# Gated linear attention layer followed by a differential attention layer

A Trainium2 kernel in Tile, and a series of changes to it. Each change is traced through the code, then its result is given.

The kernel runs a four-head gated linear attention layer and then an eight-head differential attention layer over 16 meta tokens and 512 real ones. Weights arrive by DMA and are split into high and low parts; TensorE forms the large projections from three partial products per pair, in plain units or in seven-product units. Weaver holds these projections as generators, and `W.fill`, `W.finish` and `W.defer` decide where between the attention steps their instructions are emitted. ScalarE and VectorE empty the PSUM tiles of tags ps (four slots) and bx, bv and by, and the SBUF pools hold one to five slots per tag. Semaphores and slot waits follow from the tracked accesses to each tile.

## The inputs

The reference program's inputs, by name, type and shape:

~~~text
x: float32 [1, 512, 1024]
meta: float32 [16, 1024]
g_norm: float32 [2, 1024]
gla_w_in: float32 [1, 1024, 6160]
gla_w_gate_up: float32 [1, 16, 1024]
gla_b_gate: float32 [1, 1024]
gla_gnorm: float32 [1, 2048]
gla_w_out: float32 [1, 2048, 1024]
diff_w_in: float32 [1, 1024, 8192]
diff_lam: float32 [1, 4, 128]
diff_gnorm: float32 [1, 256]
diff_w_out: float32 [1, 2048, 1024]
rel_bias: float32 [32, 8]
g_final: float32 [1024]
~~~

## The kernel

This version passes the check below. Parts that the changes do not touch are left out, as marked.

~~~python
import math
from collections import deque
from contextlib import ExitStack
import numpy as np
import concourse.bass as bass
import concourse.tile as tile
from concourse import mybir
from concourse._compat import with_exitstack
F32 = mybir.dt.float32
F32R = mybir.dt.float32r
I32 = mybir.dt.int32
AF = mybir.ActivationFunctionType
ALU = mybir.AluOpType
AX = mybir.AxisListType
PSUM = bass.MemoryType.PSUM
P = 128
D = 1024
NM = 16
M3 = 96
NR = 512
L = NM + NR
DI = 2048
KT = D // P
HT = L // 2
G_HEADS, G_HK, G_HV = 4, 256, 512
D_HEADS = 8
RANK = 16
EPS = 1e-6
LAM_INIT = 0.8 - 0.6 * math.exp(-0.3)
NEG = -1.0e30
TAU = 16.0
DECAY_LIMIT = -60.0 * TAU
NBUCK = 32
TLEN = 656
MASKS = ("diag", 1, 2, 4, 8, 16, 32, 64)
PASSES = [(k, 0, q) for k in range(4) for q in range(2)] + [(k, 1, 0) for k in range(4)]
def shape_constants():
# ... lines 38 to 47 left out
    short[:, NM] = g < NM
    short[:, NM + 1] = g >= NM
    hot = np.zeros((NBUCK + 1, TLEN), np.float32)
    for t in range(TLEN):
# ... lines 52 to 54 left out
        elif n < 16:
            hot[n, t] = 1.0
        else:
            large = 16 + int(math.log(n / 16.0) / math.log(8.0) * 16 + 1e-9)
            hot[min(large, NBUCK - 1), t] = 1.0
    return {"ident": ident, "tri": tri, "levels": np.stack(levels), "hot": hot, "short": short}
class Weaver:
    def __init__(self):
        self.queue, self.late, self.left, self.stop = deque(), [], 0.0, None
    def add(self, gen, us=0.0):
        self.queue.append(gen)
        self.left += us
        return gen
    def following(self):
        return self.queue[1] if len(self.queue) > 1 else None
    def defer(self, us, fn):
        self.late.append([us, fn])
    def spent(self, us):
        for d in self.late:
            d[0] -= us
        while self.late and self.late[0][0] <= 0:
            self.late.pop(0)[1]()
    def fill(self, us):
        while us > 0 and self.queue and self.queue[0] is not self.stop:
            try:
                c = next(self.queue[0])
            except StopIteration:
                self.queue.popleft()
                continue
            us -= c
            self.left -= c
            self.spent(c)
    def finish(self, gen=None):
        while self.queue and self.queue[0] is not self.stop and (gen is None or gen in self.queue):
            self.fill(0.1)
    def settle(self):
        while self.late:
            if self.queue and self.queue[0] is not self.stop:
                self.fill(0.1)
            else:
                self.late.pop(0)[1]()
class Part:
    def __init__(self, kind, fn):
        self.kind, self.fn, self.t, self.made = kind, fn, None, False
class Weights:
    def __init__(self, load, room):
        self.load, self.room = load, dict(room)
        self.jobs, self.fifo, self.held = deque(), deque(), 0
    def want(self, key, parts):
        self.jobs.append([key, None, parts])
        return parts
    def want_in_order(self, key, parts):
        self.fifo.extend(self.want(key, parts))
# ... lines 108 to 125 left out
    def pump(self):
        self.fetch()
        while not self.held and self.make_one():
            pass
    def use(self, p):
        if not p.made:
            self.pump()
        return p.t
    def done(self, p):
        self.room[p.kind] += 1
        self.pump()
    def take(self):
        p = self.fifo.popleft()
        self.use(p)
        return p
@with_exitstack
def trunk(ctx, tc, x, meta, g_norm, gla_w_in, gla_w_gate_up, gla_b_gate, gla_gnorm, gla_w_out,
# ... lines 143 to 151 left out
    cp = ctx.enter_context(tc.tile_pool(name="cp", bufs=1))
    wp = ctx.enter_context(tc.tile_pool(name="wp", bufs=2))
    dp = ctx.enter_context(tc.tile_pool(name="dp", bufs=2, space=bass.MemoryType.DRAM))
    ps_pool = ctx.enter_context(tc.tile_pool(name="ps", bufs=4, space=PSUM))
    pb_pool = ctx.enter_context(tc.tile_pool(name="pb", bufs=1, space=PSUM))
    xp = ctx.enter_context(tc.tile_pool(name="xp", bufs=1))
    kp = ctx.enter_context(tc.tile_pool(name="kp", bufs=1))
    uid = [0]
    def T(p, shape, dt, tag, **kw):
        uid[0] += 1
        return p.tile(shape, dt, tag=tag, name=f"{tag}_{uid[0]}", **kw)
    def pb_tile(tag):
        return T(pb_pool, [P, 512], F32, tag, bufs=2 if tag == "bx" else 1)
    turns = [0]
    def pb_pair():
        turns[0] += 1
        return [pb_tile(tag) for tag in (("bx", "bx") if turns[0] % 2 else ("bv", "by"))]
    def ps_tile():
        return T(ps_pool, [P, 512], F32, "ps")
    def by_halves(t):
        return t.rearrange("p (n c) -> p n c", n=2)
    def h2(t):
        return t.rearrange("p (a b) -> p a b", a=2)
    def urgent(fn):
        def run(*a, **kw):
            with tc.high_priority(offset=100):
                return fn(*a, **kw)
        return run
    def split(hi, lo, src, scale=None):
        if scale is None:
            act.activation(hi, src, AF.Copy)
            dve.tensor_tensor(lo, src, hi.bitcast(F32), op=ALU.subtract)
        else:
            act.activation(hi, src, AF.Copy, scale=scale)
            dve.scalar_tensor_tensor(lo, src, scale, hi.bitcast(F32), op0=ALU.mult, op1=ALU.subtract)
    def load_w(w, r0, nk, c0):
        ncol = 2048 // nk
        t = T(wp, [P, nk, ncol], F32, "raw")
        sp.dma_start(t, w[r0:r0 + nk * P, c0:c0 + ncol].rearrange("(k p) c -> p k c", p=P))
        return t
    def load_blocks(w, c0):
        t = T(wp, [P, 4, 512], F32, "raw")
        for i in range(2):
# ... lines 195 to 197 left out
    def load(key):
        return load_w(*key) if len(key) == 4 else load_blocks(*key)
    def w_pair(shape):
        return [T(wp, shape, F32R, tag) for tag in ("wh", "wl")]
    def split_w(raw, ca):
# ... lines 203 to 206 left out
    W = Weaver()
    ws = Weights(lambda *key: load(key), {"pair": 2, "sum": 1, "a11": 1, "a12": 1, "a22": 1})
    def halves_of(c):
        return [Part("pair", lambda raw, ca=ca: split_w(raw, ca)) for ca in (0, c)]
    def block_pair(src):
        wh, wl = w_pair([P, 2, 512])
        split(wh, wl, src)
        return [[t[:, i, :] for t in (wh, wl)] for i in range(2)]
    def want_unit(w, c0):
        def single(tag, b):
            def fn(raw):
                t = [T(wp, [P, 512], F32R, tag + part, bufs=1) for part in "hl"]
                split(*t, raw[:, b, :])
                return t
            return Part(tag, fn)
        def add(o, a, b):
            dve.tensor_tensor(o, a, b, op=ALU.add)
        def sums(raw):
            t = T(wp, [P, 2, 512], F32, "sum", bufs=1)
            add(t[:, 1, :], raw[:, 2, :], raw[:, 3, :])
            add(t[:, 0, :], t[:, 1, :], raw[:, 0, :])
            add(raw[:, 2, :], raw[:, 2, :], raw[:, 0, :])
            return t
        def outer(raw):
            add(raw[:, 1, :], raw[:, 1, :], su.t[:, 0, :])
            ws.room["sum"] += 1
            return block_pair(raw[:, 1:3, :])
        a11, a12, a22 = single("a11", 0), single("a12", 1), single("a22", 3)
        su = Part("sum", sums)
        s21 = Part("pair", lambda raw: block_pair(su.t))
        s43 = Part("pair", outer)
        ws.want((w, c0), [a11, su, s21, a12, s43, a22])
        return a11, a12, a22, s21, s43
    def want_plain(w, c0):
        return ws.want((w, c0), [Part("pair", lambda raw: block_pair(raw[:, 0::3, :])),
                                 Part("pair", lambda raw: block_pair(raw[:, 1:3, :]))])
    def mm3(ps, a, b, first=True, last=True, **kw):
        pairs = ((a[0], b[0]), (a[0], b[1]), (a[1], b[0]))
        for n, (l, r) in enumerate(pairs):
            pe.matmul(ps, l, r, start=first and n == 0, stop=last and n == 2, **kw)
    def split3(dst, src, lo, scale=None):
        kw = {} if scale is None else {"scale": scale}
        hi = dst[:32].bitcast(F32)
        act.activation(dst[:32], src, AF.Copy, **kw)
        act.activation(dst[96 - lo:128 - lo], src, AF.Copy, **kw)
        if scale is None:
            dve.tensor_tensor(dst[lo:lo + 32], src, hi, op=ALU.subtract)
        else:
            dve.scalar_tensor_tensor(dst[lo:lo + 32], src, scale, hi, op0=ALU.mult, op1=ALU.subtract)
    def project(w, xs, n0, nn, banks, ks=range(KT)):
        (wh, wl), (xh, xl) = w.t, xs
        nk = wh.shape[1]
# ... lines 259 to 265 left out
        if ks[-1] == nk - 1:
            ws.done(w)
    def product(bank, w, x, first=True):
        for i, (k, p, q) in enumerate(PASSES):
            pe.matmul(bank[:, :x[q].shape[2]], w[p][:, k * P:(k + 1) * P], x[q][:, k, :], start=first and i == 0,
# ... lines 271 to 273 left out
    class Unit:
        def __init__(self, u, X, sc, dst, tail):
            self.u, self.X, self.sc, self.dst, self.tail = u, X, sc, dst, tail
            self.n = X["b11"][0].shape[2]
            self.freed = None
            self.bx, self.gen, self.tags = None, self.run(), ("bx", "by")
        def __next__(self):
            return next(self.gen)
        @urgent
        def partial(self):
            t = T(up[0], [P, HT], F32, "u", bufs=3)[:, :self.n]
            act.activation(t, self.bx[:, :self.n], AF.Copy, scale=self.sc)
            return t
        def first(self):
            a11 = self.u[0]
            w = ws.use(a11)
# ... lines 290 to 293 left out
        def run(self):
# ... lines 295 to 301 left out
            def add(i, n, bank, t, sign):
                if not out:
                    out.extend(o if isinstance(o, list) else [o[:, :self.n], o[:, self.n:]] for o in self.dst())
                o, bank = out[i][n], bank[:, :self.n]
                if sign < 0:
                    dve.scalar_tensor_tensor(o, bank, -sc, t, op0=ALU.mult, op1=ALU.subtract)
                elif sc == 1.0:
                    dve.tensor_tensor(o, bank, t, op=ALU.add)
                else:
                    dve.scalar_tensor_tensor(o, bank, sc, t, op0=ALU.mult, op1=ALU.add)
# ... lines 312 to 322 left out
            def p5():
                self.bv = pb_tile("bv")
                yield from product(self.bv, ws.use(s21)[1], X["t1"])
            def p6():
                yield from product(self.bx, ws.use(s21)[0], X["t2"], False)
                self.u2 = self.partial()
# ... lines 329 to 355 left out
            if nxt:
                yield from nxt.first()
            if not self.freed:
                yield from p4()
            yield from p3()
    def rstd_of(dst, ss, n, np_=P, eps=EPS):
        dve.tensor_scalar(dst, ss, 1.0 / n, eps, op0=ALU.mult, op1=ALU.add)
        pool.tensor_tensor(dst, dst, mhalf[:np_, :dst.shape[1]], op=ALU.pow)
    BLK = [(0, NM)] + [(NM + P * b, P) for b in range(4)]
    class Head:
        pass
    def x_parts(i, pool=xp):
        t = T(pool, [P, 2, 4, HT], F32R, f"x{i}", bufs=1)
        return [t[:, j] for j in range(2)]
    X = {n: x_parts(i) for i, n in enumerate(("b11", "b21", "b22", "t1", "t2", "t4"))}
    b_all = T(kp, [P, KT, L], F32, "keep")
    hp = ctx.enter_context(tc.tile_pool(name="hp", bufs=1))
    gctx = ctx.enter_context(ExitStack())
    hT = T(hp, [P, KT, L], F32, "hT")
    gp = gctx.enter_context(tc.tile_pool(name="gp", bufs=1))
    tp = gctx.enter_context(tc.tile_pool(name="tp", bufs=5))
    up = [gctx.enter_context(tc.tile_pool(name="up", bufs=3))]
    def tmp():
        return T(tp, [P, L], F32, "t")
    ones = cp.tile([P, P], F32, name="ones")
    dve.memset(ones, 1.0)
    one1 = ones[:, 0:1]
    mhalf = cp.tile([P, 8], F32, name="mhalf")
    dve.memset(mhalf, -0.5)
    warm = ps_tile()
    def warm_up(n):
        for _ in range(n):
            pe.matmul(warm[:, :P], ones, ones, start=True, stop=True)
    warm_up(10)
    ident = cp.tile([P, P], F32, name="ident")
    sp.dma_start(ident, c_ident)
    xt = []
    grows = T(gp, [16, P], F32, "vm0")
# ... lines 394 to 413 left out
    tri = cp.tile([P, P], F32, name="tri")
    sp.dma_start(tri, c_tri)
    short = cp.tile([32, NM + 2], F32, name="short")
    sp.dma_start(short, c_short)
    gn_sb = cp.tile([P, 16], F32, name="gn_sb")
    sp.dma_start(gn_sb, g_gn.rearrange("(k p) -> p k", p=P))
    dg_sb = cp.tile([P, 2], F32, name="dg_sb")
    sp.dma_start(dg_sb, d_gn.rearrange("(k p) -> p k", p=P))
    lv = cp.tile([P, 4], F32, name="lv")
# ... lines 423 to 433 left out
    def squares(b):
        sq = z2[:, 0, :]
        n = BLK[b][1]
        act.activation(sq[:n], xt[b][:n], AF.Square, accum_out=sums0[:n, b:b + 1])
    def factor(b):
        n = BLK[b][1]
        rstd_of(sums0[:n, 5 + b:6 + b], sums0[:n, b:b + 1], D, n)
# ... lines 441 to 451 left out
    def raw_copy(b, i, eng):
# ... lines 453 to 456 left out
        else:
            dve.tensor_copy(o, pt)
    def turned(b, ks):
        for k in ks:
            pe.transpose(pts[k][:, (b - 1) * P:b * P], yt[k // 4][:, b - 1, k % 4 * P:(k % 4 + 1) * P], ident)
# ... lines 462 to 491 left out
    g_sb = cp.tile([P, 2, KT], F32, name="g_sb")
# ... lines 493 to 545 left out
    def q_gla_qk(hd, s):
# ... lines 547 to 557 left out
        for j, (u, sc, sign) in enumerate(((us[0], 1.0 / 16.0, 1.0), (us[1], 1.0, -1.0))):
            def dst(j=j):
                t = T(gp, [P, 2, L], F32, ("qs", "ks")[j])
                setattr(s, ("qs", "ks")[j], t)
                return [t[:, i, :] for i in range(2)]
            if hd:
                @urgent
                def tail(i, j=j, sign=sign):
                    d = getattr(s, ("qs", "ks")[j])[:, i, :]
                    dve.tensor_tensor(d, d, factor_of(i, sign), op=ALU.mult)
                gens.append(W.add(Unit(u, X, sc, dst, tail)))
            else:
                es = []
                @urgent
                def evac(i, banks, j=j, sc=sc, sign=sign, dst=dst, es=es):
                    if i == 0:
                        dst()
                        es.append(factor_of(0, sign))
                        if j:
                            es.append(factor_of(1, sign, T(gp, [P, L], F32, "kd")))
                    elif j == 0:
                        es.append(factor_of(1, sign))
                    o, e = getattr(s, ("qs", "ks")[j])[:, i, :], es[i]
                    for n, bank in enumerate(banks):
                        cs = slice(n * HT, (n + 1) * HT)
                        dve.scalar_tensor_tensor(o[:, cs], bank[:, :HT], sc, e[:, cs],
                                                 op0=ALU.mult, op1=ALU.mult)
                gens.append(W.add(plain_unit(u, evac)))
        return gens
    def to_tokens(vt, blocks, short_cols):
        pt, pm = ps_tile(), ps_tile()[:32, :P]
        for b, (t0, n) in enumerate(blocks[1:]):
            pe.transpose(pt[:, b * P:(b + 1) * P], vt[:, t0:t0 + n], ident)
        pe.transpose(pm, short_cols, ident)
        return pt, pm
    def plain_unit(u, evac):
        (a11, a22), (a12, a21) = [ws.use(h) for h in u]
        for i, (wa, wb) in enumerate(((a11, a12), (a21, a22))):
            banks = pb_pair()
            for j, (w, xs) in enumerate(((wa, (X["b11"], b12)), (wb, (X["b21"], X["b22"])))):
                for n, (k, p, q) in enumerate(PASSES):
                    for bank, x in zip(banks, xs):
                        pe.matmul(bank[:, :HT], w[p][:, k * P:(k + 1) * P], x[q][:, k, :],
                                  start=j == n == 0, stop=j == 1 and n == len(PASSES) - 1)
                    if n % 3 == 2:
                        yield 0.66
            evac(i, banks)
        for h in u:
            ws.done(h)
    def q_gla_v(hd, s):
        us = [want_unit(g_w_in, 2048 + 512 * hd + c) for c in (0, 256)] if hd else v_first
        def turned_back(m, vt):
            def post():
                pt, pm = to_tokens(vt, BLK, vt[:, :32])
                cs = slice(m * P, (m + 1) * P)
                split(s.v[0][:, :, cs], s.v[1][:, :, cs], pt.rearrange("p (b c) -> p b c", b=4))
                split3(s.vm[:, cs], pm, 32, short[:, NM:NM + 1])
            W.defer(2.4, post)
        gens = []
        for h, u in enumerate(us):
            vts = []
            def dst(h=h, vts=vts):
                if h == 0:
                    s.vm = T(gp, [M3, 512], F32R, "vm0")
                    s.v = [T(gp, [P, 4, 512], F32R, f"v{i}") for i in range(2)]
                vts.extend([tmp(), tmp()])
                return vts
            if hd:
                gens.append(W.add(Unit(u, X, 1.0, dst, lambda i, h=h, vts=vts: turned_back(2 * h + i, vts[i]))))
            else:
                def evac(i, banks, h=h, vts=vts, dst=dst):
                    if i == 0:
                        dst()
                    for n, bank in enumerate(banks):
                        act.activation(vts[i][:, n * HT:(n + 1) * HT], bank[:, :HT], AF.Copy)
                    turned_back(2 * h + i, vts[i])
                gens.append(W.add(plain_unit(u, evac)))
        return gens[0]
    def gla_gate(hd, s, m, src):
        e = tmp()
        act.activation(e, src, AF.Tanh, scale=0.5)
        act.activation(src, src, AF.Copy, scale=gn_sb[:, 4 * hd + m:4 * hd + m + 1])
        dve.scalar_tensor_tensor(s.z[:, m, :], e, 1.0, src, op0=ALU.add, op1=ALU.mult)
    def q_gla_z(hd, s, half, raw=False):
        u = want_unit(g_w_in, 4096 + 512 * hd + 256 * half)
        ds = []
        def dst():
            if half == 0:
                s.z = T(gp, [P, 4, L], F32, "z")
            ds.extend([s.z[:, 2 * half + i, :] for i in range(2)] if raw else [tmp(), tmp()])
            return ds
        def tail(i):
            if not raw:
                gla_gate(hd, s, 2 * half + i, ds[i])
# ... lines 652 to 655 left out
    def q_gla_out(hd, s, sink=None):
        for i in range(2):
            ws.want_in_order((g_w_out, 512 * hd, 4, 512 * i), halves_of(256))
        def gen():
            turns[0] = 0
            for c in range(4):
                h = ws.take()
                for mm in range(2):
                    m = 2 * c + mm
                    banks = pb_pair()
                    for n, (k, q, p) in enumerate(PASSES):
                        for i in range(2):
                            pe.matmul(banks[i][:, :HT], h.t[p][:, k, mm * P:(mm + 1) * P], s.y[q][k][:, i * HT:(i + 1) * HT],
                                      start=n == 0, stop=n == len(PASSES) - 1)
                        if n % 3 == 2:
                            yield 0.68
                    if mm:
                        ws.done(h)
                    for i in range(2):
                        hh = hT[:, m, i * HT:(i + 1) * HT]
                        dve.tensor_tensor(hh, hh, banks[i][:, :HT], op=ALU.add)
                    if sink is not None:
                        sink(m)
        return W.add(gen())
# ... lines 680 to 682 left out
    for k in range(KT):
        for n in range(2):
            for i, x in enumerate((X["b11"], b12) if k < 4 else (X["b21"], X["b22"])):
                pe.matmul(pgs[i][:112, :HT], glr[:, k, :], x[n][:, k % 4, :],
                          start=k == 0 and n == 0, stop=k == KT - 1 and n == 1)
        if k >= 3:
            W.fill(0.6)
    gh = T(gp, [P, L], F32R, "a0")
    for i, pg in enumerate(pgs):
        cs = slice(i * HT, (i + 1) * HT)
        act.activation(gs[0:RANK, cs], pg[0:RANK, :HT], AF.Copy)
        dve.tensor_copy(gs[64:64 + RANK, cs], pg[64:64 + RANK, :HT])
        dve.tensor_copy(gs[96:96 + RANK, cs], pg[96:96 + RANK, :HT])
        act.activation(gh[32:32 + RANK, cs], pg[32:32 + RANK, :HT], AF.Copy)
        dve.tensor_tensor(gs[32:32 + RANK, cs], pg[32:32 + RANK, :HT], gh[32:32 + RANK, cs].bitcast(F32), op=ALU.subtract)
    ordered.close()
    wur = T(gp, [P, D], F32R, "z")
    act.activation(wur, wup, AF.Copy)
    dve.tensor_tensor(wur[64:96], wup[64:96], wur[64:96].bitcast(F32), op=ALU.subtract)
    carry = T(gp, [P, L], F32, "c0")
    dve.memset(carry, 1.0)
    dve.memset(carry[:, NM::P], 0.0)
    for b in (0, 3, 4):
        raw_turn(b)
        raw_copy(b, 0, dve)
        raw_copy(b, 1, act)
    @urgent
    def decay(k):
        e = tmp()
        pus = [ps_tile()[:, :HT] for _ in range(2)]
        for i, pu in enumerate(pus):
            pe.matmul(pu, wur[:, k * P:(k + 1) * P], gs[:, i * HT:(i + 1) * HT], start=True, stop=True)
            act.activation(e[:, i * HT:(i + 1) * HT], pu, AF.Abs)
        act.activation(e, e, AF.Exp, scale=-1.0)
# ... lines 717 to 743 left out
    lam = cp.tile([P, 1], F32, name="lam")
    dgs = cp.tile([P, 2], F32, name="dgs")
# ... lines 746 to 767 left out
    def steep_scores(hd):
# ... lines 769 to 774 left out
        for i in range(2):
# ... lines 776 to 799 left out
            for lv, half in enumerate(MASKS):
                mk = T(tp, [P, P], F32, "mk", bufs=1)
                sp.dma_start(mk, c_levels[lv])
                for t0, n, nb in ((0, NM, 1), (NM, NR, 4)):
# ... lines 804 to 824 left out
                    dve.tensor_tensor(r[:c, :n].rearrange("p (b c) -> p b c", b=nb),
                                      ps[:c, :n].rearrange("p (b c) -> p b c", b=nb),
                                      mk[:c, :c].unsqueeze(1).to_broadcast([c, nb, c]), op=ALU.mult)
                    dve.tensor_tensor(acc[:c, t0:t0 + n], acc[:c, t0:t0 + n], r[:c, :n], op=ALU.add)
        sp.dma_start(steep_dr[hd][0], acc)
        sp.dma_start(steep_dr[hd][1], kd)
    @urgent
    def gla_scores(hd, s):
        s.a = [T(gp, [P, NR], F32R, f"a{i}") for i in range(2)]
        s.kd = T(gp, [P, 2, 400], F32, "kd")
        for i in range(2):
            dve.tensor_scalar(s.kd[:, i, :NM], s.ks[:, i, :NM], eL[:, 2 * hd + i, 0:1], None, op0=ALU.mult)
            dve.tensor_tensor(s.kd[:, i, NM:].rearrange("p (b c) -> p b c", b=3),
                              s.ks[:, i, NM:400].rearrange("p (b c) -> p b c", b=3),
                              eL[:, 2 * hd + i, 1:4].unsqueeze(2).to_broadcast([P, 3, P]), op=ALU.mult)
        sp.dma_start(s.kd, steep_dr[hd][1], cond=steep > 0, cond_hint=False)
        s.am = T(gp, [M3, NM], F32R, "am")
        pm = ps_tile()[:, :NM]
        for i in range(2):
            pe.matmul(pm, s.ks[:, i, :P], s.qs[:, i, :NM], start=i == 0, stop=i == 1)
        pm = pm[:32]
        r = tmp()
        dve.tensor_tensor(r[:32, :NM], pm, short[:, :NM], op=ALU.mult)
        ps = ps_tile()
        for b in range(4):
            cs = slice(NM + b * P, NM + (b + 1) * P)
            for i in range(2):
                pe.matmul(ps[:, b * P:(b + 1) * P], s.ks[:, i, cs], s.qs[:, i, cs], start=i == 0, stop=i == 1)
        dve.tensor_tensor(r[:, NM:].rearrange("p (b c) -> p b c", b=4), ps.rearrange("p (b c) -> p b c", b=4),
                          tri.unsqueeze(1).to_broadcast([P, 4, P]), op=ALU.mult)
        sp.dma_start(r, steep_dr[hd][0], cond=steep > 0, cond_hint=False)
        split3(s.am, r[:32, :NM], 64)
        split(s.a[0], s.a[1], r[:, NM:])
    @urgent
    def gla_cross(hd, s, b):
        t0, n = BLK[b]
        ps, w = ps_tile(), (b - 1) * P
        pm = ps[:32, 384:]
        for j in range(b):
            c0 = BLK[j][0]
            o = ps[:, (j - 1) * P:j * P] if j else ps[:, 384:]
            kc = slice(c0, c0 + P)
            for i in range(2):
                pe.matmul(o, s.kd[:, i, kc], s.qs[:, i, t0:t0 + n], start=i == 0, stop=i == 1)
        if b < 4:
            for i in range(2):
                kd = s.kd[:, i, :t0]
                dve.tensor_scalar(kd, kd, eL[:, 2 * hd + i, b:b + 1], None, op0=ALU.mult)
        cs = slice((b - 1) * P, b * P)
        split3(s.cm[:, cs], pm, 64)
        if b > 1:
            cs = slice(w * (b - 2) // 2, w * b // 2)
            split(s.c[0][:, cs], s.c[1][:, cs], ps[:, :w])
    def gla_ready(hd, s):
        s.cm = T(gp, [M3, 4 * P], F32R, "cm")
        s.c = [T(gp, [P, 6 * P], F32R, f"c{i}") for i in range(2)]
        for b in range(1, 5):
            gla_cross(hd, s, b)
            W.fill(1.5)
    def gla_blocks(hd, s, fill, last):
        s.y = None
        def val(b):
            return [t[:, b - 1, :] for t in s.v]
        @urgent
        def output(b):
            t0, n = BLK[b]
            po = ps_tile()
            if b == 0:
                pe.matmul(po[:NM], s.am, s.vm, start=True, stop=True)
            else:
                mm3(po, [t[:, t0 - NM:t0 - NM + P] for t in s.a], val(b), True, False)
                for j in range(1, b):
                    c0 = ((b - 1) * (b - 2) // 2 + j - 1) * P
                    mm3(po, [t[:, c0:c0 + P] for t in s.c], val(j), False, False)
                pe.matmul(po, s.cm[:, (b - 1) * P:b * P], s.vm, start=False, stop=True)
            on = tmp()[:, :512]
            st = T(tp, [P, 2], F32, "st")
            act.activation(on[:n], po[:n], AF.Square, accum_out=st[:n, 0:1])
            rstd_of(st[:n, 1:2], st[:n, 0:1], G_HV, n)
            act.activation(on[:n], po[:n], AF.Copy, scale=st[:n, 1:2])
            return on
        def take_y():
            if not last:
                y = [T(gp, [P, 4, L], F32R, f"y{i}") for i in range(2)]
                return [[t[:, m, :] for m in range(4)] for t in y], [(0, 4, y[0], y[1])]
            qk = [T(gp, [P, 2, L], F32R, tag) for tag in ("qs", "ks")]
            hi = [qk[m // 2][:, m % 2:m % 2 + 1, :] for m in range(4)]
            lo = [T(gp, [P, 1, L], F32R, "kd"), T(tp, [P, 1, L], F32R, "t"),
                  T(gp, [P, 1, L], F32R, "vm0"), T(wp, [P, 1, L], F32R, "sum", bufs=1)]
            return [[t[:, 0, :] for t in hi], [t[:, 0, :] for t in lo]], [(m, m + 1, hi[m], lo[m]) for m in range(4)]
        @urgent
        def rows(b, on):
            t0, n = BLK[b]
            if b == 0:
                s.y, s.groups = take_y()
            pt = ps_tile()
            for m in range(4):
                pe.transpose(pt[:, m * n:(m + 1) * n], on[:n, m * P:(m + 1) * P], ident[:n, :n])
            y = tmp()[:, :512].rearrange("p (m c) -> p m c", m=4)
            dve.tensor_tensor(y[:, :, :n], pt[:, :4 * n].rearrange("p (m c) -> p m c", m=4),
                              s.z[:, :, t0:t0 + n], op=ALU.mult)
            for m0, m1, hi, lo in s.groups:
                split(hi[:, :, t0:t0 + n], lo[:, :, t0:t0 + n], y[:, m0:m1, :n])
        prev = None
        for b in range(5):
            W.fill(fill[0] if b else 0.6)
            if prev is not None:
                rows(b - 1, prev)
            prev = output(b)
            W.fill(fill[1])
        W.fill(2.0)
        rows(4, prev)
    W.fill(2.4)
    pf = ps_tile()
    pe.matmul(pf[0:1, 0:1], fl[:, 1:2], one1, start=True, stop=True)
    dve.tensor_copy(fi, pf[0:1, 0:1])
    W.fill(1.5)
    steep = nc.values_load(fi[0:1, 0:1], min_val=0, max_val=P)
    with tc.If(steep > 0, label="steep"):
        sp.dma_start(hT_dr, hT)
        for hd in range(G_HEADS):
            steep_scores(hd)
        sp.dma_start(hT, hT_dr)
    W.finish(first[-1])
    token_sums(5)
    W.settle()
    for hd in range(G_HEADS):
# ... lines 952 to 968 left out
        if hd == 0:
            hot = T(gp, [P, TLEN], F32, "kd")
            sp.dma_start(hot[:NBUCK + 1], c_hot)
        W.finish()
        W.settle()
        if hd == 0:
            for m in range(4):
                gla_gate(0, s, m, h2(s.z[:, m, :]))
        if hd == 0:
            q_gla_qk(1, heads[1])
        W.stop = None
        if last:
            q_gla_out(hd - 1, heads[hd - 1])
        else:
            W.stop = q_gla_v(hd + 1, heads[hd + 1])
        gla_blocks(hd, s, (1.2, 1.2) if last else (1.9, 1.6), last)
        W.finish()
        W.stop = None
    homes = [T(gp, [P, n, L], F32R, tag) for tag, n in (("y0", 4), ("y1", 4), ("v0", 3), ("v1", 3), ("c0", 1), ("c1", 1))]
    xs2 = [t[:, k, :] for t in homes for k in range(t.shape[1])]
    xs2 = [xs2[:KT], xs2[KT:]]
    hacc = T(kp, [P, 4, D], F32, "keep")
    sums = T(kp, [P, 5], F32, "sums")
    dve.memset(sums, 1.0)
    bd = Head()
    @urgent
    def squares2(m):
        sq = tmp()
# ... lines 997 to 1001 left out
    def boundary(m):
        urgent(split)(xs2[0][m], xs2[1][m], hT[:, m, :], scale=g_sb[:, 1, m:m + 1])
        if m >= 4:
            squares2(m)
        def post():
            if m == 0:
                bd.pm = ps_tile()
            pt = ps_tile()
            for b in range(4):
                pe.transpose(pt[:, b * P:(b + 1) * P], hT[:, m, NM + b * P:NM + (b + 1) * P], ident)
            if m < 4:
                pe.transpose(bd.pm[:NM, m * P:(m + 1) * P], hT[:, m, :NM], ident)
            act.activation(hacc[:, :, m * P:(m + 1) * P], pt.rearrange("p (b c) -> p b c", b=4), AF.Copy)
            if m == 3:
                for b in range(5):
                    n = BLK[b][1]
                    t = hacc[:, b - 1, :512] if b else bd.pm[:NM, :]
                    act.activation(tmp()[:n, :512], t, AF.Square, accum_out=sums[:n, b:b + 1])
# ... lines 1020 to 1049 left out
    def halved(t):
        return t.rearrange("p k (n c) -> p k n c", n=2)
    def tokens_and_meta(t):
        return (slice(8, HT), halved(t[:, :, NM:])), (slice(0, 8), halved(t[:, :, :NM]))
# ... lines 1054 to 1060 left out
    def want_diff(c):
        ws.want_in_order((d_w_in, 0, KT, c), halves_of(P))
# ... lines 1063 to 1087 left out
    ep = ctx.enter_context(tc.tile_pool(name="ep", bufs=2))
    up[0] = ep
    B = bd.B
    X = {f"b{i + 1}{n + 1}": [t[:, :, n * HT:(n + 1) * HT] for t in B[i]] for i in range(2) for n in range(2)}
    xs2 = [[B[k // 4][j][:, k % 4, :] for k in range(KT)] for j in range(2)]
    real2 = [[by_halves(t)[:, :, 8:] for t in xs] for xs in xs2]
    def real(X):
        return {n: [t[:, :, 8:] for t in x] for n, x in X.items()}
    def token_sums2(n):
        def blocks():
            return zip(*[tokens_and_meta(hT[:, 4 * i:4 * i + 4, :]) for i in range(2)])
        def sums(name, scale=None):
# ... lines 1100 to 1102 left out
        def add(o, a, b, op):
            for (_, h1), (_, h2) in blocks():
                dve.tensor_tensor(*[(h1, h2)[i][:, :, j] for i, j in (o, a, b)], op=op)
# ... lines 1106 to 1131 left out
    RBLK = [(NR, NM)] + [(NR - P * (j + 1), P) for j in range(4)]
    HBLK = [(None, NM)] + [(t0 + (NM if t0 >= 256 else 0), P) for t0, _ in RBLK[1:]]
    @urgent
    def gate(s, m, zt):
        if s.z is None:
            s.z = T(ep, [P, 2, NR], F32, "z")
        act.activation(s.z[:, m, :], zt, AF.Tanh, scale=0.5)
        act.activation(zt, zt, AF.Copy, scale=dgs[:, m:m + 1])
        dve.scalar_tensor_tensor(s.z[:, m, :], s.z[:, m, :], 1.0, zt, op0=ALU.add, op1=ALU.mult)
    def tok_tile():
        return T(ep, [P, 2 * (256 + NM)], F32, "t", bufs=3)
    def backwards(t):
        return [by_halves(t)[:, 1 - n, HT - 1::-1] for n in range(2)]
    def v_tiles(s):
        s.v = [T(ep, [P, 4, 256], F32R, f"v{i}") for i in range(2)]
        s.vm = T(ep, [M3, 256], F32R, "vm")
    def turned_back2(s, m, vt, first=False):
        if not first:
            urgent(dve.tensor_copy)(vt[:, HT:HT + 8], vt[:, 2 * HT:2 * HT + 8])
        @urgent
        def post():
            end = L if first else 272
            pt, pm = to_tokens(vt, RBLK if first else HBLK, vt[:, end - 32:end])
            cs = slice(m * P, (m + 1) * P)
            split3(s.vm[:, cs], pm, 32, short[:, NM + 1:NM + 2])
            split(s.v[0][:, :, cs], s.v[1][:, :, cs], pt.rearrange("p (b c) -> p b c", b=4))
        W.defer(2.2 if s is not heads[-1] else 1.4, post)
    def q_diff_z(hd, s):
        zts = []
        def dst():
            zts.extend([tok_tile()[:, :NR], tok_tile()[:, :NR]])
            return zts
        return W.add(Unit(want_unit(d_w_in, 3 * DI + 256 * hd), Xr, 1.0, dst, lambda i: gate(s, i, zts[i])), 8.9)
    def q_diff_v(hd, s):
        vts = []
        def dst():
            v_tiles(s)
            vts.extend([tok_tile(), tok_tile()])
            return [backwards(vt) for vt in vts]
        return W.add(Unit(want_unit(d_w_in, 2 * DI + 256 * hd), X, 1.0, dst, lambda i: turned_back2(s, i, vts[i])), 9.2)
    def q_diff_k(hd, s):
        kts = []
        def dst():
            assert not hd or heads[hd - 1].scored
            s.k = [T(ep, [P, 2, L], F32R, f"k{i}", bufs=1) for i in range(2)]
            kts.extend([tok_tile(), tok_tile()])
            return [backwards(kt) for kt in kts]
# ... lines 1179 to 1206 left out
    def diff_steps(hd, s, ys):
        @urgent
        def scores(b):
# ... lines 1210 to 1215 left out
            for m in range(2):
                p = T(ep, [P, L], F32, "p", bufs=3)
                for c0, c1 in ([(0, nk)] if nk <= 512 else [(0, HT), (HT, L)]):
# ... lines 1219 to 1221 left out
                    dve.tensor_tensor_reduce(p[:, c0:c1], ps[:, :c1 - c0], s.T[:, c0:c1], op0=ALU.add, op1=ALU.min, scale=1.0,
                                             scalar=st[:, m:m + 1] if c0 else 1.0e38, accum_out=st[:, m:m + 1])
                act.activation(p[:, :nk], p[:, :nk], AF.Exp, scale=-1.0, bias=st[:, m:m + 1], accum_out=st[:, 2 + m:3 + m])
                r.p.append(p[:, :nk])
            dve.reciprocal(st[:, 5:6], st[:, 3:4])
            dve.scalar_tensor_tensor(st[:, 5:6], st[:, 5:6], lam, st[:, 2:3], op0=ALU.mult, op1=ALU.mult)
            dve.scalar_tensor_tensor(r.p[0], r.p[1], st[:, 5:6], r.p[0], op0=ALU.mult, op1=ALU.subtract)
            return r
        @urgent
        def turn(r):
            b, a = r.b, r.p[0]
            pt, pm = ps_tile(), ps_tile()
            for j in range(b + 1):
                pe.transpose(pt[:, j * P:(j + 1) * P], a[:, j * P:(j + 1) * P], ident)
            pe.transpose(pm[:32, :P], a[:, r.nk - 32:r.nk], ident)
            r.am = T(ep, [M3, P], F32R, "am")
            r.aT = [T(ep, [P, 512], F32R, f"aT{i}") for i in range(2)]
            w = (b + 1) * P
            split(r.aT[0][:, :w], r.aT[1][:, :w], pt[:, :w])
            split3(r.am, pm[:32, :P], 64)
        @urgent
        def values(r):
            b = r.b
            ps = ps_tile()
            po = ps[:, :256]
            for j in range(b + 1):
                mm3(po, [r.aT[i][:, j * P:(j + 1) * P] for i in range(2)],
                    [s.v[i][:, b - j, :] for i in range(2)], j == 0, False)
            pe.matmul(po, r.am, s.vm, start=False, stop=True)
            r.on = T(ep, [P, 257], F32, "on")
            ms = r.st[:, 6:7]
            act.activation(ps[:, 256:257], r.st[:, 2:3], AF.Copy, scale=16.0 * math.sqrt(EPS))
# ... lines 1254 to 1257 left out
        @urgent
        def rows(r):
            pt = ps_tile()
            for m in range(2):
                pe.transpose(pt[:, m * P:(m + 1) * P], r.on[:, m * P:(m + 1) * P], ident)
            y = T(ep, [P, 2, P], F32, "yt")
            cs = slice(r.ta, r.ta + P)
            dve.tensor_tensor(y, pt[:, :256].rearrange("p (m c) -> p m c", m=2), s.z[:, :, cs], op=ALU.mult)
            split(ys[hd][0][:, :, cs], ys[hd][1][:, :, cs], y)
        R = {}
        def A(b):
            R[b] = scores(b)
# ... lines 1270 to 1309 left out
        def finish(i, cs):
            hc = hacc[:, b, cs]
            dve.tensor_tensor(hc, hc, ps[i], op=ALU.add)
            act.activation(o[:, cs], hc, AF.Square, accum_out=st[:, i:i + 1])
# ... lines 1314 to 1339 left out
    for m in range(2):
        turned_back2(s, m, v0[:, m, :], True)
    ws.room["sum"] += 1
    s.T = bias_tile(0)
    q_diff_q(0, s)
    W.fill(2.5)
    for i in range(5):
        W.defer(0.5 + 4.0 * i, lambda i=i: token_sums2(i))
    projs, keys = [q_diff_k(0, s)], [None]
    yt = T(hp, [P, 2, 2, 2, NR], F32R, "hT")
    ys, gates, values = [], [None], [None]
    for hd in range(D_HEADS):
        last = hd == D_HEADS - 1
        s = heads[hd]
        W.finish(projs[hd])
        W.settle()
        s.scored = False
        out2 = None
        keep = {D_HEADS - 1: 0.0, D_HEADS - 2: 22.0}.get(hd, 3.0)
        if hd in (2, 4, 6):
            out2 = q_diff_out2(hd - 2, ys[hd - 2:hd])
        if not last:
            n = heads[hd + 1]
            late = hd == D_HEADS - 2
            if not late:
                gates.append(q_diff_z(hd + 1, n))
                values.append(q_diff_v(hd + 1, n))
            W.stop = q_diff_k(hd + 1, n)
            projs.append(q_diff_q(hd + 1, n))
            if late:
                values.append(q_diff_v(hd + 1, n))
                gates.append(q_diff_z(hd + 1, n))
        if hd == D_HEADS - 2:
            ws.room["none"] = 0
            wt = want_last(hd)
            def freed():
                ws.room["none"] += 2
                ws.pump()
            gates[-1].freed = freed
        (A, B, C, E), o = diff_steps(hd, s, ys), (3, 2, 1, 0)
        steps = [(A, 0), (A, 1), (B, 0), (A, 2), (C, 0), (B, 1), (E, 0), (A, 3), (C, 1), (B, 2), (E, 1), (C, 2), (B, 3),
                 (E, 2), (C, 3), (E, 3)]
        steps = [(f, o[i]) for f, i in steps]
        share = {A: 1.5, B: 1.1, C: 1.1, E: 0.5}
        if last:
            steps = steps[:6]
        W.fill(3.0)
        for n, (f, b) in enumerate(steps):
            if last and n == 4:
                if values[hd] in W.queue:
                    W.finish(values[hd])
                W.settle()
                W.fill(2.0)
            if n == 5 and gates[hd] in W.queue:
                W.finish(gates[hd])
            if last and n == 5:
                gfin = T(xp, [P, D], F32, "x0", bufs=1)
                sp.dma_start(gfin, g_final.partition_broadcast(P))
            if n == 5:
                if out2 in W.queue:
                    W.finish(out2)
                ys.append([yt[:, hd % 2, i] for i in range(2)])
            f(b)
            if f is A and b == 0:
                s.scored, W.stop = True, None
                if not last:
                    heads[hd + 1].T = bias_tile(hd + 1)
            W.fill(max((W.left - keep) * share[f] / sum(share[g] for g, _ in steps[n:]),
                       (4.0 if hd % 2 == 0 else 3.0) if n == len(steps) - 2 else 2.4 if f is C else 0.0))
    W.finish()
# ... lines 1410 to 1434 left out
_INS = ["x", "meta", "g_norm", "gla_w_in", "gla_w_gate_up", "gla_b_gate", "gla_gnorm", "gla_w_out",
        "diff_w_in", "diff_lam", "diff_gnorm", "diff_w_out", "rel_bias", "g_final"]
def build(shapes):
    import concourse.bacc as bacc
    nc = bacc.Bacc("TRN2", target_bir_lowering=False, num_devices=1, dynamic_dma_scratch_size=512)
    args = [nc.dram_tensor(f"in_{n}_dram", shp, F32, kind="ExternalInput").ap() for n, shp in shapes]
    args.append(nc.dram_tensor("out_0_dram", (1, NR, D), F32, kind="ExternalOutput").ap())
# ... lines 1442 to 1444 left out
def arrays_of(inputs):
    arrays = {n: np.ascontiguousarray(inputs[n]) for n in _INS}
    arrays.update(shape_constants())
    return arrays
# ... lines 1449 to 1455 left out
~~~

## The check

Each version is built for the chip and then run in the instruction-level simulator with its race detector on. The run must end, and the outputs must be finite and agree with the reference within bounds. A version can fail by a data race (a PSUM bank conflict among them), a semaphore race, a deadlock, NaN or inf, wrong values, a read of memory that it has not written, or a refusal by the build. The simulator fills memory that was never written with NaN and refuses most reads of bytes that still belong to an earlier tile. Tile gives a tile its slot at its first write; tiles of one tag take their slots in the order in which the code first writes them, while other ready work may be reordered; a deadlock over slots is found when the kernel is built.

## Change 1, to the kernel above

~~~diff
--- before.py
+++ after.py
@@ -839,10 +839,9 @@
                               eL[:, 2 * hd + i, 1:4].unsqueeze(2).to_broadcast([P, 3, P]), op=ALU.mult)
         sp.dma_start(s.kd, steep_dr[hd][1], cond=steep > 0, cond_hint=False)
         s.am = T(gp, [M3, NM], F32R, "am")
-        pm = ps_tile()[:, :NM]
+        pm = ps_tile()[:32, :NM]
         for i in range(2):
-            pe.matmul(pm, s.ks[:, i, :P], s.qs[:, i, :NM], start=i == 0, stop=i == 1)
-        pm = pm[:32]
+            pe.matmul(pm, s.ks[:, i, :32], s.qs[:, i, :NM], start=i == 0, stop=i == 1)
         r = tmp()
         dve.tensor_tensor(r[:32, :NM], pm, short[:, :NM], op=ALU.mult)
         ps = ps_tile()
@@ -862,8 +861,7 @@
         pm = ps[:32, 384:]
         for j in range(b):
             c0 = BLK[j][0]
-            o = ps[:, (j - 1) * P:j * P] if j else ps[:, 384:]
-            kc = slice(c0, c0 + P)
+            o, kc = (ps[:, (j - 1) * P:j * P], slice(c0, c0 + P)) if j else (pm, slice(0, 32))
             for i in range(2):
                 pe.matmul(o, s.kd[:, i, kc], s.qs[:, i, t0:t0 + n], start=i == 0, stop=i == 1)
         if b < 4:
~~~

The change narrows the stationary operand to 32 columns in the pm matmul of gla_scores and in the j == 0 matmul of gla_cross, so each writes 32 partitions. Two things are to be checked: whether split3 and the mask multiply read pm only where it is now written, and whether each accumulation group in the shared bank of ps is complete before another group's start.

In `gla_scores` the operands `s.ks[:, i, :32]` and `s.qs[:, i, :NM]` write 32 partitions by 16 columns, and the mask multiply reads `pm` against `short[:, :NM]`, the same shape. In `gla_cross`, `j == 0` writes `pm`, which is `ps[:32, 384:]`, with n = 128 columns; `split3(s.cm[:, cs], pm, 64)` reads exactly those 32 by 128 words. `split` reads `ps[:, :w]` with w = (b - 1) * 128, and j = 1 to b - 1 still write these columns on all 128 partitions.

A ps tile is 512 fp32 words, one 2 KiB bank: columns 0 to 383 serve j = 1 to 3, and 384 to 511 serve j = 0. The inner loop issues `start=i == 0` and `stop=i == 1` before j advances. The Trainium skill's page "PSUM — Partial Sum Buffer" says that a start clears written-bits over the bank and the quadrants written, not data. So the start of j = 1 clears bits of a sum that is already complete, and no later matmul addresses its columns.

Verdict: it passes the check.

Result: the version passed the check.

## Change 2, to the kernel above

~~~diff
--- before.py
+++ after.py
@@ -586,9 +586,9 @@
         return gens
     def to_tokens(vt, blocks, short_cols):
         pt, pm = ps_tile(), ps_tile()[:32, :P]
+        pe.transpose(pm, short_cols, ident)
         for b, (t0, n) in enumerate(blocks[1:]):
             pe.transpose(pt[:, b * P:(b + 1) * P], vt[:, t0:t0 + n], ident)
-        pe.transpose(pm, short_cols, ident)
         return pt, pm
     def plain_unit(u, evac):
         (a11, a22), (a12, a21) = [ws.use(h) for h in u]
@@ -612,7 +612,7 @@
                 cs = slice(m * P, (m + 1) * P)
                 split(s.v[0][:, :, cs], s.v[1][:, :, cs], pt.rearrange("p (b c) -> p b c", b=4))
                 split3(s.vm[:, cs], pm, 32, short[:, NM:NM + 1])
-            W.defer(2.4, post)
+            W.defer(1.4, post)
         gens = []
         for h, u in enumerate(us):
             vts = []
@@ -862,8 +862,7 @@
         pm = ps[:32, 384:]
         for j in range(b):
             c0 = BLK[j][0]
-            o = ps[:, (j - 1) * P:j * P] if j else ps[:, 384:]
-            kc = slice(c0, c0 + P)
+            o, kc = (ps[:, (j - 1) * P:j * P], slice(c0, c0 + P)) if j else (pm, slice(0, 32))
             for i in range(2):
                 pe.matmul(o, s.kd[:, i, kc], s.qs[:, i, t0:t0 + n], start=i == 0, stop=i == 1)
         if b < 4:
@@ -981,7 +980,7 @@
             q_gla_out(hd - 1, heads[hd - 1])
         else:
             W.stop = q_gla_v(hd + 1, heads[hd + 1])
-        gla_blocks(hd, s, (1.2, 1.2) if last else (1.9, 1.6), last)
+        gla_blocks(hd, s, (1.2, 1.2) if last else (1.7, 1.5), last)
         W.finish()
         W.stop = None
     homes = [T(gp, [P, n, L], F32R, tag) for tag, n in (("y0", 4), ("y1", 4), ("v0", 3), ("v1", 3), ("c0", 1), ("c1", 1))]
~~~

The change transposes pm before pt in to_tokens, shortens the defer of post and the fills of gla_blocks, and narrows the j == 0 matmul of gla_cross to 32 columns. Two things are to be checked: whether gla_cross reads from ps only words that its matmuls wrote, and whether the ps and t slots are freed in an order that the earlier post allows.

In `gla_cross` the tile `ps` has 512 columns, and `pm` is `ps[:32, 384:]`. For j = 0 the stationary slice is `slice(0, 32)` and the moving one has n = 128 columns, so 32 by 128 words are written, which is all that `split3(s.cm[:, cs], pm, 64)` reads. For j = 1 to b - 1 the matmuls write 128 partitions at columns (j - 1) * 128 onward. `split` runs only for b > 1 and reads `ps[:, :w]`, w = (b - 1) * 128, just those columns. Each pair over i closes before the next start, which clears bits and not data.

`to_tokens` first writes `pm`, then `pt`, two of four ps slots, and `post` reads both before any further ps tile is written. A value unit takes two t tiles of five slots, and their last reader is the transposes in `post`; a delay of 1.4 in place of 2.4 puts that reader earlier in the code. `W.settle()` still runs every `post` before `gla_blocks`, and its shorter fills stop at `W.stop`, ahead of the next `q_gla_v`.

Verdict: it passes the check.

Result: the version passed the check.

## Change 3, to the kernel above

This one passes the check and is taken as given; later changes start from it.

~~~diff
--- before.py
+++ after.py
@@ -9,6 +9,7 @@
 F32 = mybir.dt.float32
 F32R = mybir.dt.float32r
 I32 = mybir.dt.int32
+U16 = mybir.dt.uint16
 AF = mybir.ActivationFunctionType
 ALU = mybir.AluOpType
 AX = mybir.AxisListType
@@ -61,6 +62,7 @@
 class Weaver:
     def __init__(self):
         self.queue, self.late, self.left, self.stop = deque(), [], 0.0, None
+        self.away = []
     def add(self, gen, us=0.0):
         self.queue.append(gen)
         self.left += us
@@ -69,7 +71,22 @@
         return self.queue[1] if len(self.queue) > 1 else None
     def defer(self, us, fn):
         self.late.append([us, fn])
+    def follow(self, *steps):
+        self.away.append([steps[0][0], list(steps)])
+    def onward(self, us=0.0):
+        for d in list(self.away):
+            d[0] -= us
+            while d[0] <= 0:
+                d[1].pop(0)[1]()
+                if not d[1]:
+                    self.away.remove(d)
+                    break
+                d[0] += d[1][0][0]
+    def land(self):
+        while self.away:
+            self.onward(1000.0)
     def spent(self, us):
+        self.onward(us)
         for d in self.late:
             d[0] -= us
         while self.late and self.late[0][0] <= 0:
@@ -370,6 +387,7 @@
     X = {n: x_parts(i) for i, n in enumerate(("b11", "b21", "b22", "t1", "t2", "t4"))}
     b_all = T(kp, [P, KT, L], F32, "keep")
     hp = ctx.enter_context(tc.tile_pool(name="hp", bufs=1))
+    mp = ctx.enter_context(tc.tile_pool(name="mp", bufs=1))
     gctx = ctx.enter_context(ExitStack())
     hT = T(hp, [P, KT, L], F32, "hT")
     gp = gctx.enter_context(tc.tile_pool(name="gp", bufs=1))
@@ -377,6 +395,29 @@
     up = [gctx.enter_context(tc.tile_pool(name="up", bufs=3))]
     def tmp():
         return T(tp, [P, L], F32, "t")
+    def words(t):
+        return t.bitcast(U16)
+    def turn_by_dma(planes, groups, ends, done):
+        n = planes.shape[2]
+        vd = T(dp, [2, P, 2, n], U16, "vd", bufs=3)
+        rows = vd.rearrange("m p h c -> (m p h) c")
+        raw = planes.rearrange("p m c -> p (m c)")[:, :2 * NR].rearrange("p (b c) -> p b c", c=2 * P)
+        left, lands = [0, 1], []
+        @urgent
+        def leave(m, src):
+            pl = words(planes[:, m, :]).rearrange("p (h c) -> p h c", h=2)
+            act.activation(pl, words(src).rearrange("p (c h) -> p h c", h=2), AF.Copy)
+            act.dma_start(vd[m], pl)
+            left.remove(m)
+            if not left:
+                W.follow((6.0, turn), (9.0, lambda: done(raw, lands[0][:32, 0, :])))
+        def turn():
+            for blocks, c0 in groups:
+                o = words(raw[:, blocks, :])
+                sp.dma_start(o, rows[:, c0:c0 + P * o.shape[1]], transpose=True)
+            lands.append(T(mp, [P, 1, 2 * P], F32, "lands"))
+            sp.dma_start(words(lands[0]), rows[:, ends:ends + P], transpose=True)
+        return leave
     ones = cp.tile([P, P], F32, name="ones")
     dve.memset(ones, 1.0)
     one1 = ones[:, 0:1]
@@ -613,6 +654,13 @@
                 split(s.v[0][:, :, cs], s.v[1][:, :, cs], pt.rearrange("p (b c) -> p b c", b=4))
                 split3(s.vm[:, cs], pm, 32, short[:, NM:NM + 1])
             W.defer(2.4, post)
+        def turner(h):
+            @urgent
+            def done(pt, pm):
+                cs = slice(256 * h, 256 * h + 256)
+                split(s.v[0][:, :, cs], s.v[1][:, :, cs], pt)
+                split3(s.vm[:, cs], pm, 32, short[:, NM:NM + 1])
+            return turn_by_dma(b_all[:, 2 * h:2 * h + 2, :], [(slice(0, 4), NM)], 0, done)
         gens = []
         for h, u in enumerate(us):
             vts = []
@@ -623,7 +671,7 @@
                 vts.extend([tmp(), tmp()])
                 return vts
             if hd:
-                gens.append(W.add(Unit(u, X, 1.0, dst, lambda i, h=h, vts=vts: turned_back(2 * h + i, vts[i]))))
+                gens.append(W.add(Unit(u, X, 1.0, dst, lambda i, vts=vts, leave=turner(h): leave(i, vts[i]))))
             else:
                 def evac(i, banks, h=h, vts=vts, dst=dst):
                     if i == 0:
@@ -981,6 +1029,7 @@
             q_gla_out(hd - 1, heads[hd - 1])
         else:
             W.stop = q_gla_v(hd + 1, heads[hd + 1])
+        W.land()
         gla_blocks(hd, s, (1.2, 1.2) if last else (1.9, 1.6), last)
         W.finish()
         W.stop = None
@@ -1155,7 +1204,17 @@
             cs = slice(m * P, (m + 1) * P)
             split3(s.vm[:, cs], pm, 32, short[:, NM + 1:NM + 2])
             split(s.v[0][:, :, cs], s.v[1][:, :, cs], pt.rearrange("p (b c) -> p b c", b=4))
-        W.defer(2.2 if s is not heads[-1] else 1.4, post)
+        @urgent
+        def done(pt, pm):
+            split3(s.vm, pm, 32, short[:, NM + 1:NM + 2])
+            split(s.v[0], s.v[1], pt)
+        if first or s is heads[-1]:
+            W.defer(2.2 if first else 1.4, post)
+        else:
+            if m:
+                s.leave = turn_by_dma(T(ep, [P, 2, 536], F32, "planes", bufs=1),
+                                      [(slice(3, 1, -1), 0), (slice(1, None, -1), 272)], 240, done)
+            s.leave(m, vt[:, :536])
     def q_diff_z(hd, s):
         zts = []
         def dst():
@@ -1234,8 +1293,8 @@
             for j in range(b + 1):
                 pe.transpose(pt[:, j * P:(j + 1) * P], a[:, j * P:(j + 1) * P], ident)
             pe.transpose(pm[:32, :P], a[:, r.nk - 32:r.nk], ident)
-            r.am = T(ep, [M3, P], F32R, "am")
-            r.aT = [T(ep, [P, 512], F32R, f"aT{i}") for i in range(2)]
+            r.am = T(ep, [M3, P], F32R, "am", bufs=1)
+            r.aT = [T(ep, [P, 512], F32R, f"aT{i}", bufs=1) for i in range(2)]
             w = (b + 1) * P
             split(r.aT[0][:, :w], r.aT[1][:, :w], pt[:, :w])
             split3(r.am, pm[:32, :P], 64)
@@ -1353,6 +1412,7 @@
         s = heads[hd]
         W.finish(projs[hd])
         W.settle()
+        W.land()
         s.scored = False
         out2 = None
         keep = {D_HEADS - 1: 0.0, D_HEADS - 2: 22.0}.get(hd, 3.0)
~~~

## Change 4, on top of change 3

~~~diff
--- before.py
+++ after.py
@@ -1212,9 +1212,9 @@
             W.defer(2.2 if first else 1.4, post)
         else:
             if m:
-                s.leave = turn_by_dma(T(ep, [P, 2, 536], F32, "planes", bufs=1),
+                s.leave = turn_by_dma(T(ep, [P, 2, 544], F32, "planes", bufs=1),
                                       [(slice(3, 1, -1), 0), (slice(1, None, -1), 272)], 240, done)
-            s.leave(m, vt[:, :536])
+            s.leave(m, vt)
     def q_diff_z(hd, s):
         zts = []
         def dst():
~~~

The change widens planes from 536 to 544 columns and has s.leave copy the whole of vt instead of its first 536 columns. Two things are to be checked: whether turn's column offsets and the raw view of planes still select the words that done expects, and whether all 544 columns of vt are written before leave reads them.

With n = 544, `leave` still puts source column c into column c of `rows`. `turn` reads columns 0 to 255, then 272 to 527, and for `lands` 240 to 367, all inside 544. `raw` is the first 1024 of the 1088 words in `planes`, again four blocks of 256. The blocks and the end columns therefore reach `done` in the same order.

`tok_tile()` is 2 * (256 + 16) = 544 columns wide, and `by_halves` cuts it into two halves of 272. `backwards` takes `HT - 1::-1`, 264 columns of each half: 0 to 263 and 272 to 535. The copy in `turned_back2` fills 264 to 271 from 528 to 535. No line writes 536 to 543 of `vt`. `s.leave(m, vt)` now makes the activation in `leave` read `words(src)` over all 544 columns, so it reads eight columns that this t tile never received, whose bytes still belong to an earlier tile. The simulator refuses that read. A chip would copy stale bits into `vd` columns that `turn` never reads, so no output would change there.

Verdict: it reads memory that it has not written, or goes out of bounds.

Result: the version read memory that it had not written, or went out of bounds.

~~~text
RuntimeError: Attempt to read data for sbuf tensor t_1633_9286 (id: 1179) accessed memory that's potentially conflicting with
  - y1_1449_8154 (line 179, id: 1055)
~~~
